# A change to a kernel

A Trainium2 kernel in raw Bass. Each change is traced through the code before it is run; then its result is given, and at the end why.

## The inputs

From the reference program:

~~~python
D_MODEL = 1024
BATCH = 1
SEQ = 256
DEPTH = 2
HEAD_DIM = 64
N_MIX_HEADS = D_MODEL // HEAD_DIM
A_Q_HEADS = N_MIX_HEADS // 2
A_KV_HEADS = 2
B_Q_HEADS = N_MIX_HEADS - A_Q_HEADS
B_KV_HEADS = 2
MIX_WIDTH = (A_Q_HEADS + B_Q_HEADS) * HEAD_DIM
QA_W = A_Q_HEADS * HEAD_DIM
KVA_W = A_KV_HEADS * HEAD_DIM
QB_W = B_Q_HEADS * HEAD_DIM
KVB_W = B_KV_HEADS * HEAD_DIM
IN_WIDTH = QA_W + 2 * KVA_W + QB_W + 2 * KVB_W
SPLITS = [QA_W, QA_W + KVA_W, QA_W + 2 * KVA_W, QA_W + 2 * KVA_W + QB_W,
          QA_W + 2 * KVA_W + QB_W + KVB_W]
BLOCK = 128
WINDOW = 128
GRID_W = 64
ROPE_THETA = 10000.0
ROPE_FREQS = HEAD_DIM // 4
PEER_HEADS = 8
PEER_NKEYS = 128
PEER_EXPERTS = PEER_NKEYS * PEER_NKEYS
PEER_DKEY = 256
PEER_TOPK = 16
PEER_CHUNK = 128
DEEPNORM_ALPHA = (2.0 * DEPTH) ** 0.25
DEEPNORM_BETA = (8.0 * DEPTH) ** -0.25
LN_EPS = 1e-5
RMS_EPS = 1e-6
NEG_INF = -1e30
DEPTH_2 = 1
MEM_LEN = 256
CONV_WIDTH = D_MODEL // 2
CONV_K = 3
ATT_HEADS = 8
KV_GROUPS = 2
def setup_inputs(seed=0):
    out = dict(first_inputs(seed))
    for name, value in second_inputs(seed + 1).items():
        if name != "x":
            out[name + "_2"] = value
    return out
def setup_inputs(seed=0):
    import zlib
    import numpy as np
    out = dict(_drawn_inputs(seed))
    spreads = {}
    factors = {'qn_g': 8.0,
     'kn_g': 7.188,
     'sink': 8.0,
     'gn_a_g': 3.714,
     'gn_b_g': 5.013,
     'pe_kc_2': 7.963}
    for name, (base, spread) in spreads.items():
        noise = np.random.default_rng([zlib.crc32(name.encode()), seed]).standard_normal(out[name].shape)
        drawn = base * np.exp(spread * noise) if base else spread * noise
        out[name] = __import__('jax').numpy.asarray(drawn.astype(out[name].dtype))
    for name, factor in factors.items():
        out[name] = (out[name] * factor).astype(out[name].dtype)
    return out
~~~

## The kernel

This version passes the check below. Parts that the changes do not touch are left out, as marked.

~~~python
import math
import numpy as np
import concourse.bass as bass
from concourse import mybir
from contextlib import ExitStack
P = 128
D = 1024
S = 256
DEPTH = 2
KB = D // P
TT = S // P
HD = 64
CW = 256
CHUNK = KB * CW
N_IN, N_O, N_WQ = 6, 4, 8
# ... lines 16 to 21 stand in the diff
NCMP = 15
CMPJ = 32
FF = 2816
NFB = FF // P
XH = 4
ALPHA = (2.0 * DEPTH) ** 0.25
NEG = -1e30
ARENA = NK * S
TAIL = 26624
SQ = 0.125
PERM = [0, 4, 1, 5, 2, 6, 3, 7]
def build(nc, A, out):
    F32, U32, I32, F32R = mybir.dt.float32, mybir.dt.uint32, mybir.dt.int32, mybir.dt.float32r
    ALU, ACT, AX = mybir.AluOpType, mybir.ActivationFunctionType, mybir.AxisListType
    MUL, ADD, SUB, MAX = ALU.mult, ALU.add, ALU.subtract, ALU.max
    ctx = ExitStack()
    with ctx:
        def sb(name, shape, dt=F32):
            return ctx.enter_context(nc.sbuf_tensor(name, shape, dt))
        def sem(name):
            return ctx.enter_context(nc.semaphore(name))
        arena = sb("arena", [P, ARENA])
# ... lines 44 to 54 left out
        ring = sb("ring", [P, 2, CHUNK])
        h = sb("h", [P, TT, D])
        wh = sb("wh", [P, 4, QW], F32R)
        wl = sb("wl", [P, 4, QW], F32R)
# ... lines 59 to 66 left out
        iota16 = sb("iota16", [P, TOPK])
# ... lines 68 to 82 left out
        s16 = region(30208, PH, 4 * TOPK)
        i16 = region(30720, PH, 4 * TOPK)
        s16c = sb("s16c", [P, 4, TOPK])
        i16c = sb("i16c", [P, 4, TOPK], U32)
        qsc = sb("qsc", [P, 2 * HD + 8])
        cand = peer_k[:, 0:2, :].rearrange("p t (i k) -> p t i k", i=1)[:, :, 0, :]
        candr = peer_k[:, 2:4, :].rearrange("p t (i k) -> p t i k", i=1)[:, :, 0, :]
        oneh = peer_k[:, 4:6, :].rearrange("p a b -> p (a b)").rearrange("p (a b) -> p a b", b=TOPK)
        t16 = sb("t16", [P, TT * TOPK])
        p16 = sb("p16", [P, TT * TOPK], U32)
        pj = sb("pj", [P, 2, TT * TOPK], U32)
        pf = sb("pf", [P, 2, TT * TOPK])
        sel = sb("sel", [P, 3, TT, PH * TOPK])
        selT = sb("selT", [P, 3, S])
# ... lines 97 to 103 stand in the diff
            return PS[:, 2 * s:2 * s + 2, :].rearrange("p a b -> p (a b)")
        acc = PS[:, 4:8, :].rearrange("p (t c) n -> p t (c n)", t=TT)
        chunk_in = [sem(f"chunk_in{s}") for s in (0, 1)]
        high_ready = [sem(f"high_ready{q}") for q in range(4)]
        parts_ready = [sem(f"parts_ready{q}") for q in range(4)]
        parts_free = [sem(f"parts_free{q}") for q in range(4)]
        xh_ready = [sem(f"xh_ready{s}") for s in (0, 1)]
        chunk_free = [sem(f"chunk_free{s}") for s in (0, 1)]
        act_full = [sem(f"act_full{s}") for s in range(4)]
        dve_full = [sem(f"dve_full{s}") for s in range(4)]
        slot_free = [sem(f"slot_free{s}") for s in range(4)]
# ... lines 115 to 128 left out
        mem_free = sem("mem_free")
        shifted_ready = sem("shifted_ready")
        probs_ready = sem("probs_ready")
        sinkarg_ready, sinkexp_ready = sem("sinkarg_ready"), sem("sinkexp_ready")
# ... lines 133 to 148 stand in the diff
        ang_ready, trig_ready = sem("ang_ready"), sem("trig_ready")
        gate_arg, gate_exp = sem("gate_arg"), sem("gate_exp")
        kb_ready = sem("kb_ready")
        hid_ready = sem("hid_ready")
# ... lines 153 to 157 left out
        dve_own, act_own, pool_own = sem("dve_own"), sem("act_own"), sem("pool_own")
# ... lines 159 to 229 left out
        def _(sp):
            def stream(src, n):
                with sp.Fori(0, n // 2) as i:
                    for s in (0, 1):
                        sp.wait_ge(chunk_free[s], 2)
                        sp.sem_inc(chunk_free[s], -2)
                        sp.dma_start(ring[:, s, :], src(2 * i + s)).then_inc(chunk_in[s], 16)
            def gain(at, *rows, block2=False):
                sp.wait_ge(gain_free[at], 1)
                sp.sem_inc(gain_free[at], -1)
                dst = (gains0, gains1, gains2)[at + block2 * at]
                for i, g in enumerate(rows):
                    sp.dma_start(dst[:, i, 0:g.shape[-1]],
                                 g.partition_broadcast(P)).then_inc(gain_in[2 * at + i], 16)
            for s in (0, 1):
                sp.sem_inc(chunk_free[s], 2)
            gain(0, A["ln_in_g"], A["ln_in_b"])
            with sp.Fori(0, DEPTH) as l:
                stream(lambda c: A["w_in"][l, c], N_IN)
                sp.wait_ge(arena_free, 1)
                sp.sem_inc(arena_free, -1)
                sp.dma_start(ropeA[:, :, :, :], A["c_ropeA"]).then_inc(rope_in, 16)
                gain(1, A["gn_g"][l])
                sp.dma_start(biasB[:, :, :, :], A["c_biasB"]).then_inc(bias_in, 16)
                sp.wait_ge(keys_free, 1)
                sp.sem_inc(keys_free, -1)
                sp.dma_start(peer_k[:, :, :], A["peer_keys"][l]).then_inc(keys_in, 16)
# ... lines 257 to 264 stand in the diff
            sp.sem_inc(arena_free, -1)
            gain(1, A["norm_mix_pre_2"], block2=True)
            for i, (dst, src) in enumerate((
                    (causal[:, :, :], A["c_causal"]), (cmpbias[:, :, :], A["c_cmpbias"]),
                    (cmpmask[:, :, :], A["c_cmpmask"]), (hmask[:, :], A["c_hmask"]),
                    (peT[:, :, :], A["pe_2"]), (convw[:, :, :], A["conv_2"]),
                    (w2k[:, :, :, :], A["w2_2"]), (invf[:, :], A["c_invf"].partition_broadcast(P)))):
                sp.dma_start(dst, src).then_inc(consts_in[i], 16)
            sp.dma_start(pos_f[:, :].bitcast(I32), A["pos_2"]).then_inc(consts_in[8], 16)
            stream(lambda c: A["w_in_2"][2 + c], N_CONV + N_PROJ2 - 2)
# ... lines 275 to 287 left out
            sp.wait_ge(chunk_free[0], 2)
            sp.sem_inc(chunk_free[0], -2)
            sp.dma_start(ring[:, 0, :], A["w_down_2"][NFB // 2 - 1]).then_inc(chunk_in[0], 16)
            sp.wait_ge(out_ready, 1)
            sp.sem_inc(out_ready, -1)
            sp.dma_start(out.rearrange("b (t p) d -> p (b t) d", p=P), h[:, :, :]).then_inc(out_done, 16)
            sp.wait_ge(out_done, 16)
        @block.gpsimd
        def _(pool):
            def own(ins):
                ins.then_inc(pool_own, 1)
                pool.wait_ge(pool_own, 1)
                pool.sem_inc(pool_own, -1)
# ... lines 301 to 319 left out
            def low_parts(n):
                def chunk(s):
                    for q in range(3):
                        pool.wait_ge(high_ready[q], 1)
                        pool.sem_inc(high_ready[q], -1)
                        pool.tensor_tensor(wl[:, q, :], ring[:, s, q * QW:(q + 1) * QW],
                                           wh[:, q, :].bitcast(F32), SUB).then_inc(
                                               parts_ready[q] if q < 2 else pool_own, 1)
                    pool.wait_ge(pool_own, 1)
                    pool.sem_inc(pool_own, -1)
                    pool.sem_inc(parts_ready[2], 1)
                    pool.sem_inc(chunk_free[s], 1)
                with pool.Fori(0, n // 2):
                    for s in (0, 1):
                        chunk(s)
                if n % 2:
                    chunk(0)
            with pool.Fori(0, DEPTH):
# ... lines 338 to 343 left out
                for t in range(TT):
# ... lines 345 to 349 left out
                    own(pool.tensor_tensor(x[:, 8:10, :], x[:, 8:10, :],
                                           qsc[:, HD:2 * HD].unsqueeze(1).to_broadcast([P, 2, HD]), MUL))
# ... lines 352 to 355 left out
                    own(pool.engine_nop())
                pool.sem_inc(rotated_ready, 1)
                power(16)
                power(16, 16)
# ... lines 360 to 376 stand in the diff
            pool.wait_ge(mem_free, 1)
            pool.sem_inc(mem_free, -1)
            pool.dma_start(memr[:, :, :], A["mem_2"][0].rearrange("(t p) d -> p t d", p=P)).then_inc(mem_in, 16)
            pool.dma_start(gainm[:, :], A["norm_mem_2"].partition_broadcast(P)).then_inc(memgain_in, 16)
            power(TT)
            power(TT)
            low_parts(4)
            power(TT)
            power(TT)
            low_parts(4)
# ... lines 387 to 394 left out
        def _(pe):
# ... lines 396 to 398 left out
            def transposes(s, full, pairs):
                pe.wait_ge(slot_free[s], 1)
                pe.sem_inc(slot_free[s], -1)
                for dst, src in pairs:
                    n = src.shape[0]
                    last = pe.transpose(dst, src, ident[0:n, 0:n])
                last.then_inc(full[s], 1)
# ... lines 406 to 412 left out
            def rows_by_chunk(s, full, width=CW):
                pe.wait_ge(slot_free[s], 1)
                pe.sem_inc(slot_free[s], -1)
                for q in range(4):
                    pe.wait_ge(parts_ready[q], 1)
                    pe.sem_inc(parts_ready[q], -1)
# ... lines 419 to 505 left out
            with pe.Fori(0, DEPTH):
# ... lines 507 to 526 left out
                def value(u, r):
                    at = 2 * (1 - u // 4) + u // 2 % 2
# ... lines 529 to 534 left out
                def key_scores(c, s):
# ... lines 536 to 542 left out
                    last.then_inc(act_full[1], 1)
# ... lines 544 to 554 left out
                def experts():
                    for j in range(2):
                        pe.wait_ge(slot_free[j], 1)
                        pe.sem_inc(slot_free[j], -1)
                        for q in (2 * j, 2 * j + 1):
                            pe.wait_ge(parts_ready[q], 1)
                            pe.sem_inc(parts_ready[q], -1)
                            for k in range(4):
                                at = 4 * (q % 2) + k
                                for i, (w, x) in enumerate(((wh, xh), (wh, xl), (wl, xh))):
                                    last = pe.matmul(PS[:, 2 * j, 0:S], w[:, q, k * P:(k + 1) * P], x[:, at, :],
                                                     start=at + i == 0, stop=at + i == 9)
# ... lines 567 to 588 stand in the diff
                                  start=True, stop=False)
                with pe.Fori(0, NPAIR - 1):
                    weigh()
                weigh(end=True)
                pe.drain().then_inc(acc_ready, 1)
# ... lines 594 to 596 left out
            loop2(N_CONV, chunk_by_cols, dve_full)
            loop2(N_PROJ2 - 2, rows_by_chunk, dve_full)
# ... lines 599 to 605 left out
            for kv in range(2):
# ... lines 607 to 610 left out
                for c in range(4):
                    s = c % 2
                    pe.wait_ge(chunk_in[s], 16)
                    pe.sem_inc(chunk_in[s], -16)
# ... lines 615 to 617 left out
                    if c < 3:
                        last.then_inc(chunk_free[s], 2)
                last.then_inc(act_full[kv], 1)
# ... lines 621 to 712 left out
        def _(act):
            def high(s, q):
                if q == 0:
                    act.wait_ge(chunk_in[s], 16)
                    act.sem_inc(chunk_in[s], -16)
                act.wait_ge(parts_free[q], 1)
                act.sem_inc(parts_free[q], -1)
                act.activation(wh[:, q, :], ring[:, s, q * QW:(q + 1) * QW], ACT.Copy).then_inc(high_ready[q], 1)
            def high_parts(n, between=None, result=None, peel=0, late=None):
                for q in range(4):
                    high(0, q)
                if between:
                    between()
                def chunk(c, s, later=True):
                    for q in range(3):
                        high(s, q)
                    if result:
                        result(c - 1, 1 - s)
                    high(s, 3)
                    if late and later:
                        late(c - 2, s)
                if peel:
                    chunk(1, 1, False)
                    chunk(2, 0)
                if n > 2:
                    with act.Fori(peel, (n - 1) // 2) as i:
                        chunk(2 * i + 1, 1)
                        chunk(2 * i + 2, 0)
                if n % 2 == 0:
                    chunk(n - 1, 1)
                if result:
                    result(n - 1, (n - 1) % 2)
                if late:
                    late(n - 2, n % 2)
                    late(n - 1, 1 - n % 2)
# ... lines 748 to 762 left out
            def attention(units, scale, sink=lambda u: False, turned=None):
                def exps(u):
# ... lines 765 to 773 left out
                    else:
                        last.then_inc(act_own, 1)
                        act.wait_ge(act_own, 1)
                        act.sem_inc(act_own, -1)
# ... lines 778 to 793 left out
            act.dma_start(h[:, :, :], A["x"][0].rearrange("(t p) d -> p t d", p=P)).then_inc(x_in, 16)
            act.dma_start(qkg[:, :, :], A["qk_g"].partition_broadcast(P)).then_inc(consts_in[20], 16)
            act.dma_start(sinks[:, :, :], A["sink"].partition_broadcast(P)).then_inc(consts_in[21], 16)
            for q in range(4):
                act.sem_inc(parts_free[q], 1)
            with act.Fori(0, DEPTH):
# ... lines 800 to 806 left out
                high_parts(N_O, to_xT)
                def scores_out(c, s):
                    act.wait_ge(act_full[1], 1)
                    act.sem_inc(act_full[1], -1)
                    act.wait_ge(scores_used, 1)
                    act.sem_inc(scores_used, -1)
                    act.activation(scc[s][:, :, :], PS[:, 2, :].rearrange("p (a n) -> p a n", a=4),
                                   ACT.Copy).then_inc(act_own, 1)
                    act.wait_ge(act_own, 1)
                    act.sem_inc(act_own, -1)
# ... lines 817 to 874 stand in the diff
                act.sem_inc(ang_ready, -1)
                act.activation(angs[:, 6, :], angs[:, 2, :], ACT.Sin)
                act.activation(angs[:, 7, :], angs[:, 3, :], ACT.Sin).then_inc(trig_ready, 1)
            def raw_out():
                for t in range(TT):
                    evac(t, kcvT[:, :, t * P:(t + 1) * P], ps2(t)[:, 0:2 * P].rearrange("p (k n) -> p k n", k=2))
                act.drain().then_inc(evac_done, 1)
            high_parts(N_CONV + N_PROJ2 - 2, to_xT_and_trig)
            high_parts(2, raw_out)
# ... lines 884 to 886 left out
            for kv in range(2):
                act.wait_ge(act_full[kv], 1)
                act.sem_inc(act_full[kv], -1)
                act.sem_inc(chunk_free[1], 2)
                act.activation(hid[0:2 * NCMP, kv, :], PS[0:2 * NCMP, 2 * kv, 0:CW],
                               ACT.Silu).then_inc(slot_free[kv], 1)
            act.drain().then_inc(hid_ready, 1)
# ... lines 894 to 896 left out
            act.drain().then_inc(evac_done, 1)
            act.wait_ge(act_full[0], 1)
            act.sem_inc(act_full[0], -1)
            act.activation(kcT[0:HD, 0:NCMP], PS[0:HD, 0, 0:NCMP], ACT.Copy)
            act.activation(kcT[HD:P, NCMP:2 * NCMP], PS[HD:P, 0, 0:NCMP], ACT.Copy).then_inc(slot_free[0], 1)
# ... lines 902 to 915 left out
            def silu(c, s):
                act.wait_ge(act_full[s], 1)
# ... lines 918 to 925 left out
        def _(dve):
            def own(ins):
                ins.then_inc(dve_own, 1)
                dve.wait_ge(dve_own, 1)
                dve.sem_inc(dve_own, -1)
            def bc(ap, *shape):
                return ap.to_broadcast([P, *shape])
# ... lines 933 to 981 left out
            def low(s, q, freed=1):
                dve.wait_ge(high_ready[q], 1)
                dve.sem_inc(high_ready[q], -1)
                part = dve.tensor_tensor(wl[:, q, :], ring[:, s, q * QW:(q + 1) * QW],
                                         wh[:, q, :].bitcast(F32), SUB)
                if q < 3:
                    part.then_inc(parts_ready[q], 1)
                else:
                    own(part)
                    dve.sem_inc(parts_ready[3], 1)
                    dve.sem_inc(chunk_free[s], freed)
            def low_parts(n):
                with dve.Fori(0, n // 2):
                    for s in (0, 1):
                        low(s, 3)
                if n % 2:
                    low(0, 3)
# ... lines 999 to 1049 left out
            with dve.Fori(0, DEPTH) as l:
# ... lines 1051 to 1069 left out
                for ab in range(2):
                    at = 640 if ab == 0 else 1408
# ... lines 1072 to 1077 left out
                def first(u, s):
# ... lines 1079 to 1083 left out
                def finish(u, s):
# ... lines 1085 to 1093 left out
                    at = 512 * ab + 256 * g
# ... lines 1095 to 1103 left out
                    if u % 4 == 3:
                        own(dve.engine_nop())
                        c = slice(16 * (1 - ab), 16 * (1 - ab) + 16)
                        dve.tensor_scalar(ve[:, c], ve[:, c], 1.0 / HD, 1e-6, MUL, ADD).then_inc(var_ready, 1)
# ... lines 1108 to 1122 left out
                with dve.Fori(0, N_O // 2) as i:
                    for s in (0, 1):
                        low(s, 3)
                        take_rows(s)
                        c = bass.ds(512 * i + 256 * s, 256)
                        dve.scalar_tensor_tensor(h[:, :, c], h[:, :, c], ALPHA,
                                                 PS[:, 2 * s:2 * s + 2, 0:CW], MUL,
                                                 ADD).then_inc(slot_free[s], 1)
# ... lines 1131 to 1152 stand in the diff
                low(0, 3)
                low(1, 3)
                with dve.Fori(0, N_WQ // 2 - 1) as i:
# ... lines 1156 to 1211 stand in the diff
                own(dve.tensor_reduce(gsm[:, :], g3, AX.X, ADD))
# ... lines 1213 to 1273 stand in the diff
            dve.sem_inc(arena_free, 1)
            rms_norm(h, tmp1, 1)
            low_xT()
            for i in range(9):
# ... lines 1278 to 1280 left out
            own(dve.tensor_tensor(a3[:, 0, :, :], bc(posv[:, :].unsqueeze(2), 3, 32),
                                  bc(invf[:, :].unsqueeze(1), 3, 32), MUL))
# ... lines 1283 to 1605 left out
~~~

## The check

Each version is built for the chip and then run in the instruction-level simulator with its race detector on. The run must end, and the outputs must be finite and agree with the reference within bounds. A version can fail by a data race, a semaphore race, a deadlock, NaN or inf, wrong values, a read of memory that it has not written, or a refusal by the build. The simulator fills memory that was never written with NaN and refuses most reads of bytes that still belong to an earlier tile.

## Change 1, to the kernel above

~~~diff
--- before.py
+++ after.py
@@ -16,6 +16,8 @@
 NK = 128
 QW = CHUNK // 4
 NPAIR = NK // 2
+N_ROUTE = 36
+N_GATE = N_ROUTE + 2
 PH, TOPK = 8, 16
 N_CONV, N_PROJ2 = 6, 6
 P2W = 1304
@@ -97,7 +99,8 @@
         gsm = sb("gsm", [P, TT * PH])
         ohA = gains0[:, 0, :].rearrange("p (s n k) -> p s n k", s=2, n=4)
         ohB = gains0[:, 1, :].rearrange("p (s n k) -> p s n k", s=2, n=4)
-        gst = sb("gst", [P, 2, 4 * NK])
+        stg = sb("stg", [P, 2, 2 * S])
+        acts = nc.dram_tensor("acts", (DEPTH, NPAIR, P, 2 * S), F32, kind="Internal").ap()
         wst = [m[:, 0:2, :] for m in (xh, xl)]
         PS = ctx.enter_context(nc.psum_tensor("PS", [P, 8, 512], F32))
         def ps2(s):
@@ -133,16 +136,18 @@
         vals_ready = sem("vals_ready")
         evac_done = sem("evac_done")
         oneh_ready = sem("oneh_ready")
-        choices_ready = sem("choices_ready")
-        gates_ready = [sem(f"gates_ready{s}") for s in (0, 1)]
-        gates_used = [sem(f"gates_used{s}") for s in (0, 1)]
+        pool_lows_done = sem("pool_lows_done")
+        acts_out = [sem(f"acts_out{s}") for s in (0, 1)]
+        acts_saved = [sem(f"acts_saved{s}") for s in (0, 1)]
+        acts_in = [sem(f"acts_in{s}") for s in (0, 1)]
+        acts_used = [sem(f"acts_used{s}") for s in (0, 1)]
+        gated_ready = [sem(f"gated_ready{j}") for j in (0, 1)]
+        cast_ready = [sem(f"cast_ready{j}") for j in (0, 1)]
         oneh_used = [sem(f"oneh_used{s}") for s in (0, 1)]
         gates_done = sem("gates_done")
-        routing_done = sem("routing_done")
         wst_ready = [sem(f"wst_ready{s}") for s in (0, 1)]
         wst_used = [sem(f"wst_used{s}") for s in (0, 1)]
         acc_ready = sem("acc_ready")
-        gelu_done = sem("gelu_done")
         smarg_ready, smexp_ready = sem("smarg_ready"), sem("smexp_ready")
         mem_in = sem("mem_in")
         memgain_in = sem("memgain_in")
@@ -257,8 +262,44 @@
                 stream(lambda c: A["w_o"][l, c], N_O)
                 gain(1, A["ln1_g"][l], A["ln1_b"][l])
                 stream(lambda c: A["peer_wq"][l, c], N_WQ)
-                stream(lambda c: A["peer_u"][l, c], NPAIR)
-                stream(lambda c: A["peer_v"][l, c], NPAIR)
+                def load_u(c, s):
+                    sp.wait_ge(chunk_free[s], 2)
+                    sp.sem_inc(chunk_free[s], -2)
+                    sp.dma_start(ring[:, s, :], A["peer_u"][l, c]).then_inc(chunk_in[s], 16)
+                def load_v(c, s):
+                    sp.wait_ge(chunk_free[s], 2)
+                    sp.sem_inc(chunk_free[s], -2)
+                    sp.dma_start(ring[:, s, :], A["peer_v"][l, c]).then_inc(chunk_in[s], 16)
+                def save_acts(c, s):
+                    sp.wait_ge(acts_out[s], 1)
+                    sp.sem_inc(acts_out[s], -1)
+                    sp.dma_start(acts[l, c], stg[:, s, :]).then_inc(acts_saved[s], 16)
+                def load_acts(c, s):
+                    sp.dma_start(stg[:, s, :], acts[l, c]).then_inc(acts_in[s], 16)
+                for c in range(3):
+                    load_u(c, c % 2)
+                with sp.Fori(0, NPAIR // 2 - 2) as i:
+                    save_acts(2 * i, 0)
+                    load_u(2 * i + 3, 1)
+                    save_acts(2 * i + 1, 1)
+                    load_u(2 * i + 4, 0)
+                save_acts(NPAIR - 4, 0)
+                load_u(NPAIR - 1, 1)
+                save_acts(NPAIR - 3, 1)
+                load_v(0, 0)
+                save_acts(NPAIR - 2, 0)
+                load_v(1, 1)
+                save_acts(NPAIR - 1, 1)
+                for s in (0, 1):
+                    sp.wait_ge(acts_saved[s], 16)
+                    sp.sem_inc(acts_saved[s], -16)
+                    load_acts(s, s)
+                with sp.Fori(1, NPAIR // 2) as i:
+                    for s in (0, 1):
+                        load_v(2 * i + s, s)
+                        sp.wait_ge(acts_used[s], 1)
+                        sp.sem_inc(acts_used[s], -1)
+                        load_acts(2 * i + s, s)
                 gain(0, A["ln2_g"][l], A["ln2_b"][l])
             stream(lambda c: A["w_in_2"][c], 2)
             sp.wait_ge(arena_free, 1)
@@ -360,17 +401,20 @@
                 low_parts(N_O)
                 power(TT)
                 low_parts(N_WQ)
-                low_parts(NPAIR)
-                pool.wait_ge(choices_ready, 1)
-                pool.sem_inc(choices_ready, -1)
-                av = arena[:, :].rearrange("p (e n) -> p n e", n=S)
-                with pool.Fori(0, S // 8) as i:
+                pool.sem_inc(pool_lows_done, 1)
+                with pool.Fori(0, N_ROUTE // 2):
                     for s in (0, 1):
-                        pool.wait_ge(gates_ready[s], 1)
-                        pool.sem_inc(gates_ready[s], -1)
-                        a = av[:, bass.ds(8 * i + 4 * s, 4), :]
-                        pool.tensor_tensor(a, a, gst[:, s, :].rearrange("p (n e) -> p n e", n=4),
-                                           MUL).then_inc(gates_used[s], 1)
+                        for q in (0, 2):
+                            pool.wait_ge(high_ready[q], 1)
+                            pool.sem_inc(high_ready[q], -1)
+                            pool.tensor_tensor(wl[:, q, :], ring[:, s, q * QW:(q + 1) * QW],
+                                               wh[:, q, :].bitcast(F32), SUB).then_inc(
+                                                   parts_ready[q] if q == 0 else pool_own, 1)
+                        pool.wait_ge(pool_own, 1)
+                        pool.sem_inc(pool_own, -1)
+                        pool.sem_inc(parts_ready[2], 1)
+                        pool.sem_inc(chunk_free[s], 1)
+                pool.sem_inc(pool_lows_done, 1)
                 power(TT)
             power(TT)
             low_parts(N_CONV + N_PROJ2)
@@ -567,22 +611,33 @@
                             if q % 2 == 0:
                                 last.then_inc(parts_free[q], 1)
                         last.then_inc(act_full[j], 1)
-                with pe.Fori(0, NPAIR):
+                def gates(s):
+                    pe.wait_ge(oneh_ready, 1)
+                    pe.sem_inc(oneh_ready, -1)
+                    pe.wait_ge(slot_free[2 + s], 1)
+                    pe.sem_inc(slot_free[2 + s], -1)
+                    for n in range(4):
+                        last = pe.matmul(PS[:, 4 + 2 * s, n * P:(n + 1) * P], ohA[:, s, n, :], ohB[:, s, n, :],
+                                         start=True, stop=True)
+                    last.then_inc(act_full[2 + s], 1)
+                with pe.Fori(0, N_GATE):
                     experts()
                 pe.wait_ge(src_ready, 1)
                 pe.sem_inc(src_ready, -1)
                 for t in range(TT):
-                    transposes(t, dve_full, [(ps2(t)[:, i * P:(i + 1) * P], sel[:, i, t, :]) for i in range(3)])
-                with pe.Fori(0, S // 8):
-                    for s in (0, 1):
-                        pe.wait_ge(oneh_ready, 1)
-                        pe.sem_inc(oneh_ready, -1)
-                        pe.wait_ge(slot_free[s], 1)
-                        pe.sem_inc(slot_free[s], -1)
-                        for n in range(4):
-                            last = pe.matmul(PS[:, 2 * s, n * P:(n + 1) * P], ohA[:, s, n, :], ohB[:, s, n, :],
-                                             start=True, stop=True)
-                        last.then_inc(act_full[s], 1)
+                    transposes(2 + t, dve_full,
+                               [(ps2(2 + t)[:, i * P:(i + 1) * P], sel[:, i, t, :]) for i in range(3)])
+                with pe.Fori(0, 6):
+                    for k in range(2):
+                        experts()
+                        for m in range(3):
+                            gates((3 * k + m) % 2)
+                with pe.Fori(0, 14):
+                    experts()
+                    for m in range(2):
+                        gates(m)
+                for s in (2, 3):
+                    pe.wait_ge(slot_free[s], 1)
                 for t in range(TT):
                     for c in range(2):
                         pe.matmul(acc[:, t, c * 512:(c + 1) * 512], identa[:, :], h[:, t, c * 512:(c + 1) * 512],
@@ -817,58 +872,90 @@
                     act.sem_inc(slot_free[1], 1)
                     act.sem_inc(scores_ready, 1)
                 high_parts(N_WQ, to_xT, lambda c, s: evac(0, qTc[:, s, :, :], halves(0), s), 1, scores_out)
-                def expert(c, s, j):
+                def expert(c, s, j, first=False):
                     act.wait_ge(act_full[j], 1)
                     act.sem_inc(act_full[j], -1)
                     act.sem_inc(parts_free[2 * j + 1], 1)
-                    act.activation(arena[:, bass.ts(2 * c + j, S)], PS[:, 2 * j, 0:S],
-                                   ACT.Gelu).then_inc(slot_free[j], 1)
-                def experts(c, s):
+                    if j == 0 and not first:
+                        act.wait_ge(acts_saved[s], 16)
+                        act.sem_inc(acts_saved[s], -16)
+                    last = act.activation(stg[:, s, j * S:(j + 1) * S], PS[:, 2 * j, 0:S], ACT.Gelu)
+                    if j == 0:
+                        last.then_inc(slot_free[0], 1)
+                    else:
+                        last.then_inc(act_own, 1)
+                        act.wait_ge(act_own, 1)
+                        act.sem_inc(act_own, -1)
+                        act.sem_inc(slot_free[1], 1)
+                        act.sem_inc(acts_out[s], 1)
+                def experts(c, s, first=False):
                     high(s, 0)
-                    expert(c - 1, 1 - s, 0)
+                    expert(c - 1, 1 - s, 0, first)
                     high(s, 1)
                     high(s, 2)
                     expert(c - 1, 1 - s, 1)
                     high(s, 3)
+                av = arena[:, :].rearrange("p (e n) -> p n e", n=S)
+                def gates_out(at, s):
+                    act.wait_ge(act_full[2 + s], 1)
+                    act.sem_inc(act_full[2 + s], -1)
+                    act.sem_inc(oneh_used[s], 1)
+                    act.activation(av[:, bass.ds(at, 4), :], PS[:, 4 + 2 * s, :].rearrange("p (n e) -> p n e", n=4),
+                                   ACT.Copy).then_inc(slot_free[2 + s], 1)
                 for q in range(4):
                     high(0, q)
-                early = TAIL // (4 * S)
-                experts(1, 1)
-                experts(2, 0)
-                with act.Fori(1, early) as i:
+                experts(1, 1, True)
+                experts(2, 0, True)
+                with act.Fori(1, N_ROUTE // 2) as i:
                     experts(2 * i + 1, 1)
                     experts(2 * i + 2, 0)
-                act.wait_ge(routing_done, 1)
-                act.sem_inc(routing_done, -1)
-                with act.Fori(early, NPAIR // 2 - 1) as i:
-                    experts(2 * i + 1, 1)
-                    experts(2 * i + 2, 0)
-                experts(NPAIR - 1, 1)
-                expert(NPAIR - 1, 1, 0)
-                expert(NPAIR - 1, 1, 1)
-                act.drain().then_inc(gelu_done, 1)
                 act.wait_ge(smarg_ready, 1)
                 act.sem_inc(smarg_ready, -1)
                 act.activation(sel[:, 2, :, :], sel[:, 2, :, :], ACT.Exp).then_inc(smexp_ready, 1)
-                for s in (0, 1):
-                    act.sem_inc(gates_used[s], 1)
-                with act.Fori(0, S // 8):
-                    for s in (0, 1):
-                        act.wait_ge(act_full[s], 1)
-                        act.sem_inc(act_full[s], -1)
-                        act.sem_inc(oneh_used[s], 1)
-                        act.wait_ge(gates_used[s], 1)
-                        act.sem_inc(gates_used[s], -1)
-                        act.activation(gst[:, s, :], PS[:, 2 * s, :], ACT.Copy).then_inc(act_own, 1)
-                        act.wait_ge(act_own, 1)
-                        act.sem_inc(act_own, -1)
-                        act.sem_inc(gates_ready[s], 1)
-                        act.sem_inc(slot_free[s], 1)
-                for s in (0, 1):
-                    act.wait_ge(gates_used[s], 1)
-                    act.sem_inc(gates_used[s], -1)
-                act.sem_inc(gates_done, 1)
-                high_parts(NPAIR)
+                experts(N_ROUTE + 1, 1)
+                experts(N_ROUTE + 2, 0)
+                with act.Fori(0, 6) as i:
+                    for k in range(2):
+                        experts(2 * i + N_GATE + 1 + k, 1 - k)
+                        for m in range(3):
+                            gates_out(24 * i + 12 * k + 4 * m, (3 * k + m) % 2)
+                with act.Fori(0, 6) as i:
+                    for k in range(2):
+                        experts(2 * i + N_GATE + 13 + k, 1 - k)
+                        for m in range(2):
+                            gates_out(16 * i + 8 * k + 144 + 4 * m, m)
+                experts(NPAIR - 1, 1)
+                for m in range(2):
+                    gates_out(S - 16 + 4 * m, m)
+                expert(NPAIR - 1, 1, 0)
+                expert(NPAIR - 1, 1, 1)
+                for m in range(2):
+                    gates_out(S - 8 + 4 * m, m)
+                act.drain().then_inc(gates_done, 1)
+                def cast(s, j, first=False):
+                    act.wait_ge(gated_ready[j], 1)
+                    act.sem_inc(gated_ready[j], -1)
+                    if not first:
+                        act.wait_ge(wst_used[j], 1)
+                        act.sem_inc(wst_used[j], -1)
+                        act.sem_inc(parts_free[2 * j + 1], 1)
+                    act.activation(wst[0][:, j, :], stg[:, s, j * S:(j + 1) * S], ACT.Copy).then_inc(cast_ready[j], 1)
+                def weights(s, first=False):
+                    high(s, 0)
+                    cast(s, 0, first)
+                    high(s, 1)
+                    high(s, 2)
+                    cast(s, 1, first)
+                    high(s, 3)
+                weights(0, True)
+                with act.Fori(0, NPAIR // 2 - 1):
+                    weights(1)
+                    weights(0)
+                weights(1)
+                for j in range(2):
+                    act.wait_ge(wst_used[j], 1)
+                    act.sem_inc(wst_used[j], -1)
+                    act.sem_inc(parts_free[2 * j + 1], 1)
             def to_xT_and_trig():
                 to_xT()
                 act.wait_ge(ang_ready, 1)
@@ -1131,22 +1218,30 @@
                 own(dve.engine_nop())
                 layer_norm(h, h, 1)
                 low_xT()
-                def best_keys(c, s):
+                def best_keys(c, s, beside=None):
                     dve.wait_ge(scores_ready, 1)
                     dve.sem_inc(scores_ready, -1)
                     for a in range(4):
                         dve.max(s16c[:, a, 0:8], scc[s][:, a, :])
                     own(dve.engine_nop())
+                    if beside:
+                        beside(0)
                     for a in range(4):
                         dve.max_index(i16c[:, a, 0:8], s16c[:, a, 0:8], scc[s][:, a, :])
                         dve.match_replace(scr[:, a, :], s16c[:, a, 0:8], scc[s][:, a, :], -3e38)
                     own(dve.engine_nop())
+                    if beside:
+                        beside(1)
                     for a in range(4):
                         dve.max(s16c[:, a, 8:16], scr[:, a, :])
                     own(dve.engine_nop())
+                    if beside:
+                        beside(2)
                     for a in range(4):
                         dve.max_index(i16c[:, a, 8:16], s16c[:, a, 8:16], scr[:, a, :])
                     own(dve.engine_nop())
+                    if beside:
+                        beside(3)
                     dve.tensor_copy(s16[:, c, :], s16c[:, :, :].rearrange("p a k -> p (a k)"))
                     own(dve.tensor_copy(i16[:, c, :], i16c[:, :, :].rearrange("p a k -> p (a k)")))
                     dve.sem_inc(scores_used, 1)
@@ -1156,56 +1251,73 @@
                     for s in (0, 1):
                         low(s, 3)
                         best_keys(2 * i + s, s)
-                best_keys(N_WQ - 2, 0)
-                best_keys(N_WQ - 1, 1)
-                with dve.Fori(0, PH // 2) as cc:
-                    for u in (0, 3):
-                        c = 2 * cc + u // 3
-                        sv = s16[:, c, :].rearrange("p (t a k) -> p t a k", t=TT, a=2)
-                        iv = i16[:, c, :].rearrange("p (t a k) -> p t a k", t=TT, a=2)
+                def low_odd(k):
+                    low(k // 2 % 2, 2 * (k % 2) + 1)
+                dve.wait_ge(pool_lows_done, 1)
+                dve.sem_inc(pool_lows_done, -1)
+                best_keys(N_WQ - 2, 0, low_odd)
+                best_keys(N_WQ - 1, 1, low_odd)
+                with dve.Fori(0, PH) as c:
+                    sv = s16[:, c, :].rearrange("p (t a k) -> p t a k", t=TT, a=2)
+                    iv = i16[:, c, :].rearrange("p (t a k) -> p t a k", t=TT, a=2)
+                    def is_one(a):
+                        own(dve.tensor_tensor(oneh[:, :, :], bc(iota16[:, :].unsqueeze(1), TT * TOPK, TOPK),
+                                              bc(pf[:, a, :].unsqueeze(2), TT * TOPK, TOPK), ALU.is_equal))
+                    def pick(a):
                         for t in range(TT):
-                            dve.tensor_tensor(cand[:, t, :].rearrange("p (i j) -> p i j", i=TOPK),
-                                              bc(sv[:, t, 0, :].unsqueeze(2), TOPK, TOPK),
-                                              bc(sv[:, t, 1, :].unsqueeze(1), TOPK, TOPK), ADD)
+                            x = oneh[:, TOPK * t:TOPK * t + TOPK, :]
+                            dve.tensor_tensor(x, x, bc(iv[:, t, a, :].unsqueeze(1), TOPK, TOPK), MUL)
                         own(dve.engine_nop())
-                        low(u % 2, 3)
-                        for t in range(TT):
-                            dve.max(t16[:, TOPK * t:TOPK * t + 8], cand[:, t, :])
-                        own(dve.engine_nop())
-                        for t in range(TT):
-                            k = TOPK * t
-                            dve.max_index(p16[:, k:k + 8], t16[:, k:k + 8], cand[:, t, :])
-                            dve.match_replace(candr[:, t, :], t16[:, k:k + 8], cand[:, t, :], -3e38)
-                        own(dve.engine_nop())
-                        for t in range(TT):
-                            dve.max(t16[:, TOPK * t + 8:TOPK * t + 16], candr[:, t, :])
-                        own(dve.engine_nop())
-                        for t in range(TT):
-                            k = TOPK * t + 8
-                            dve.max_index(p16[:, k:k + 8], t16[:, k:k + 8], candr[:, t, :])
-                        own(dve.engine_nop())
-                        low((u + 1) % 2, 3)
-                        dve.tensor_scalar(pj[:, 0, :], p16[:, :], 4, None, ALU.logical_shift_right)
-                        own(dve.tensor_scalar(pj[:, 1, :], p16[:, :], 15, None, ALU.bitwise_and))
-                        own(dve.tensor_copy(pf[:, :, :], pj[:, :, :]))
-                        for a in range(2):
-                            own(dve.tensor_tensor(oneh[:, :, :], bc(iota16[:, :].unsqueeze(1), TT * TOPK, TOPK),
-                                                  bc(pf[:, a, :].unsqueeze(2), TT * TOPK, TOPK), ALU.is_equal))
-                            for t in range(TT):
-                                x = oneh[:, TOPK * t:TOPK * t + TOPK, :]
-                                dve.tensor_tensor(x, x, bc(iv[:, t, a, :].unsqueeze(1), TOPK, TOPK), MUL)
-                            own(dve.engine_nop())
-                            own(dve.tensor_reduce(sel[:, a, :, bass.ts(c, TOPK)],
-                                                  oneh[:, :, :].rearrange("p (t k) j -> p t k j", t=TT), AX.X, ADD))
-                        low((u + 2) % 2, 3)
-                        for t in range(TT):
-                            dve.tensor_scalar(sel[:, 2, t, bass.ts(c, TOPK)], t16[:, TOPK * t:TOPK * t + TOPK],
-                                              t16[:, TOPK * t:TOPK * t + 1], None, SUB)
-                        own(dve.engine_nop())
+                    def picked(a):
+                        own(dve.tensor_reduce(sel[:, a, :, bass.ts(c, TOPK)],
+                                              oneh[:, :, :].rearrange("p (t k) j -> p t k j", t=TT), AX.X, ADD))
+                    for t in range(TT):
+                        dve.tensor_tensor(cand[:, t, :].rearrange("p (i j) -> p i j", i=TOPK),
+                                          bc(sv[:, t, 0, :].unsqueeze(2), TOPK, TOPK),
+                                          bc(sv[:, t, 1, :].unsqueeze(1), TOPK, TOPK), ADD)
+                    own(dve.engine_nop())
+                    low_odd(0)
+                    for t in range(TT):
+                        dve.max(t16[:, TOPK * t:TOPK * t + 8], cand[:, t, :])
+                    own(dve.engine_nop())
+                    low_odd(1)
+                    for t in range(TT):
+                        k = TOPK * t
+                        dve.max_index(p16[:, k:k + 8], t16[:, k:k + 8], cand[:, t, :])
+                        dve.match_replace(candr[:, t, :], t16[:, k:k + 8], cand[:, t, :], -3e38)
+                    own(dve.engine_nop())
+                    low_odd(2)
+                    for t in range(TT):
+                        dve.max(t16[:, TOPK * t + 8:TOPK * t + 16], candr[:, t, :])
+                    own(dve.engine_nop())
+                    low_odd(3)
+                    for t in range(TT):
+                        k = TOPK * t + 8
+                        dve.max_index(p16[:, k:k + 8], t16[:, k:k + 8], candr[:, t, :])
+                    own(dve.engine_nop())
+                    dve.tensor_scalar(pj[:, 0, :], p16[:, :], 4, None, ALU.logical_shift_right)
+                    own(dve.tensor_scalar(pj[:, 1, :], p16[:, :], 15, None, ALU.bitwise_and))
+                    low_odd(4)
+                    own(dve.tensor_copy(pf[:, :, :], pj[:, :, :]))
+                    is_one(0)
+                    pick(0)
+                    low_odd(5)
+                    picked(0)
+                    is_one(1)
+                    low_odd(6)
+                    pick(1)
+                    picked(1)
+                    for t in range(TT):
+                        dve.tensor_scalar(sel[:, 2, t, bass.ts(c, TOPK)], t16[:, TOPK * t:TOPK * t + TOPK],
+                                          t16[:, TOPK * t:TOPK * t + 1], None, SUB)
+                    own(dve.engine_nop())
+                    low_odd(7)
                 dve.sem_inc(keys_free, 1)
-                dve.sem_inc(routing_done, 1)
                 dve.sem_inc(smarg_ready, 1)
-                low_parts(NPAIR - 3 * PH)
+                dve.wait_ge(pool_lows_done, 1)
+                dve.sem_inc(pool_lows_done, -1)
+                for q in range(4):
+                    low(0, q, 2)
                 dve.wait_ge(smexp_ready, 1)
                 dve.sem_inc(smexp_ready, -1)
                 g3 = sel[:, 2, :, :].rearrange("p t (h k) -> p (t h) k", h=PH)
@@ -1213,61 +1325,84 @@
                 own(dve.reciprocal(gsm[:, :], gsm[:, :]))
                 own(dve.tensor_tensor(g3, g3, bc(gsm[:, :].unsqueeze(2), TT * PH, TOPK), MUL))
                 dve.sem_inc(src_ready, 1)
+                for q in range(4):
+                    low(1, q, 2)
+                for q in range(4):
+                    low(0, q, 2)
                 for t in range(TT):
-                    dve.wait_ge(dve_full[t], 1)
-                    dve.sem_inc(dve_full[t], -1)
+                    dve.wait_ge(dve_full[2 + t], 1)
+                    dve.sem_inc(dve_full[2 + t], -1)
                     dve.tensor_copy(selT[:, :, t * P:(t + 1) * P],
-                                    ps2(t)[:, 0:3 * P].rearrange("p (i n) -> p i n", i=3)).then_inc(slot_free[t], 1)
+                                    ps2(2 + t)[:, 0:3 * P].rearrange("p (i n) -> p i n", i=3)
+                                    ).then_inc(slot_free[2 + t], 1)
                 own(dve.engine_nop())
-                dve.wait_ge(gelu_done, 1)
-                dve.sem_inc(gelu_done, -1)
-                dve.sem_inc(choices_ready, 1)
-                av = arena[:, :].rearrange("p (e n) -> p n e", n=S)
-                def onehots(i, s):
-                    at = 8 * i + 4 * s
+                def onehots(at, s):
+                    dve.wait_ge(oneh_used[s], 1)
+                    dve.sem_inc(oneh_used[s], -1)
                     dve.tensor_tensor(ohB[:, s, :, :], bc(iota[:, :].unsqueeze(1), 4, P),
                                       bc(selT[:, 1, bass.ds(at, 4)].unsqueeze(2), 4, P), ALU.is_equal)
                     for n in range(4):
                         last = dve.tensor_scalar(ohA[:, s, n, :], iota[:, :], selT[:, 0, bass.ds(at + n, 1)],
                                                  selT[:, 2, bass.ds(at + n, 1)], ALU.is_equal, MUL)
                     last.then_inc(oneh_ready, 1)
-                onehots(0, 0)
-                onehots(0, 1)
-                with dve.Fori(1, S // 8) as i:
-                    for s in (0, 1):
-                        dve.wait_ge(oneh_used[s], 1)
-                        dve.sem_inc(oneh_used[s], -1)
-                        onehots(i, s)
+                for s in (0, 1):
+                    dve.sem_inc(oneh_used[s], 1)
+                with dve.Fori(0, 6) as i:
+                    for k in range(2):
+                        for m in range(3):
+                            low(1 - k, m, 2)
+                            onehots(24 * i + 12 * k + 4 * m, (3 * k + m) % 2)
+                        low(1 - k, 3, 2)
+                with dve.Fori(0, 6) as i:
+                    for k in range(2):
+                        for m in range(2):
+                            low(1 - k, m, 2)
+                            onehots(16 * i + 8 * k + 144 + 4 * m, m)
+                        low(1 - k, 2, 2)
+                        low(1 - k, 3, 2)
+                for m in range(2):
+                    low(1, m, 2)
+                    onehots(S - 16 + 4 * m, m)
+                low(1, 2, 2)
+                low(1, 3, 2)
+                for m in range(2):
+                    onehots(S - 8 + 4 * m, m)
                 for s in (0, 1):
                     dve.wait_ge(oneh_used[s], 1)
                     dve.sem_inc(oneh_used[s], -1)
                 dve.wait_ge(gates_done, 1)
                 dve.sem_inc(gates_done, -1)
-                def stage(c, j):
-                    w = arena[:, bass.ts(2 * c + j, S)]
-                    own(dve.tensor_copy(wst[0][:, j, :], w))
-                    dve.tensor_tensor(wst[1][:, j, :], w, wst[0][:, j, :].bitcast(F32),
+                def gated(c, s, j):
+                    if j == 0:
+                        dve.wait_ge(acts_in[s], 16)
+                        dve.sem_inc(acts_in[s], -16)
+                    a = stg[:, s, j * S:(j + 1) * S]
+                    dve.tensor_tensor(a, a, arena[:, bass.ts(2 * c + j, S)], MUL).then_inc(gated_ready[j], 1)
+                def stage(s, j):
+                    dve.wait_ge(cast_ready[j], 1)
+                    dve.sem_inc(cast_ready[j], -1)
+                    dve.tensor_tensor(wst[1][:, j, :], stg[:, s, j * S:(j + 1) * S], wst[0][:, j, :].bitcast(F32),
                                       SUB).then_inc(wst_ready[j], 1)
-                def weights(c, s):
-                    for j in range(2):
-                        dve.wait_ge(wst_used[j], 1)
-                        dve.sem_inc(wst_used[j], -1)
-                        dve.sem_inc(parts_free[2 * j + 1], 1)
-                        stage(c, j)
-                        low(s, 2 * j)
-                        low(s, 2 * j + 1, 2)
+                def weights(c, s, ahead=True, again=True):
+                    low(s, 0)
+                    if ahead:
+                        gated(c + 1, 1 - s, 0)
+                    stage(s, 0)
+                    low(s, 1)
+                    low(s, 2)
+                    if ahead:
+                        gated(c + 1, 1 - s, 1)
+                    stage(s, 1)
+                    low(s, 3, 2)
+                    if again:
+                        dve.sem_inc(acts_used[s], 1)
                 for j in range(2):
-                    stage(0, j)
-                    low(0, 2 * j)
-                    low(0, 2 * j + 1, 2)
+                    gated(0, 0, j)
                 with dve.Fori(0, NPAIR // 2 - 1) as i:
+                    weights(2 * i, 0)
                     weights(2 * i + 1, 1)
-                    weights(2 * i + 2, 0)
-                weights(NPAIR - 1, 1)
-                for j in range(2):
-                    dve.wait_ge(wst_used[j], 1)
-                    dve.sem_inc(wst_used[j], -1)
-                    dve.sem_inc(parts_free[2 * j + 1], 1)
+                weights(NPAIR - 2, 0, True, False)
+                weights(NPAIR - 1, 1, False, False)
                 dve.wait_ge(acc_ready, 1)
                 dve.sem_inc(acc_ready, -1)
                 layer_norm(acc, h, 0)
~~~

### Trace

1. Hunks in order.
 - Constants `N_ROUTE = 36` and `N_GATE = 38`.
 - `gst` [P, 2, 4*NK] becomes `stg` [P, 2, 2*S], the same 4 KiB per partition, and DRAM `acts` is added.
 - 7 semaphores go and 13 come.
 - SP interleaves u and v loads with saves and loads of `acts`.
 - Pool does parts 0 and 2 of 36 u chunks and no longer gates.
 - PE puts `gates` (banks 4 and 6) among `experts` (banks 0 and 2), and the `sel` transposes move to slots 2 and 3.
 - ACT writes Gelu to `stg` and gates to `arena`, and casts `wst[0]`.
 - DVE does the odd parts during routing, then all parts, the one-hots, `gated` and `stage`.

2. PE counts. `experts()` runs 38 + 6*2 + 14 = 64 times = NPAIR. `gates` runs 6*2*3 + 14*2 = 64 times = S/4. Slots go 0,1,0 then 1,0,1, so the sequence alternates and enters the second loop at 0.

3. ACT counts. High parts: chunk 0; 1, 2; `Fori(1, 18)` gives 3..36; 37, 38; the first six trips give 39..50; the next six give 51..62; then 63. Odd chunks get s=1 everywhere. `experts(39)` evacuates chunk 38 and then three gates, as PE issues them. The `at` values are 0..140, 144..236, 240, 244, 248, 252, four tokens each: all 256 columns.

4. DVE counts. `low_odd(k)` over 0..7 is (s0: q1, q3), (s1: q1, q3), twice, hence four chunks. Two `best_keys` calls use k 0..3 each, so 4 chunks, and 8 routing trips give 32: total 36, equal to Pool's. Then come chunk 36 (s0), 37 (s1), 38 (s0), 39..50, 51..62 and 63. Each chunk frees `chunk_free` by 2 in all (1+1 before chunk 36, 2 after).

5. Can Pool and DVE race on `high_ready[1]` or `parts_ready[0]`? DVE passes `pool_lows_done` after Pool's last w_q part, and again before `low(0, q, 2)` takes parts 0 and 2. The second increment needs 36 chunks, which needs DVE past its first wait, so the two cannot merge. Pool's next step is `power(TT)`, which stood between the u parts and the next weights before too; its body is left out.

6. Is there a cycle at the start of routing? `best_keys(6)` now waits for u chunk 0's high part, which ACT issues after `scores_out(7)`. That call needs an eighth credit of `scores_used`. Six `best_keys` are complete, so an initial count of 2 suffices, matching the two `scc` buffers; the initial increment is left out. With 2, `low_odd(2)` waits for chunk 1's part 1, which waits for `expert(0, 0, 0)`, which needs chunk 0's part 1, already made by `low_odd(0)`.

7. Softmax crossing. ACT finishes `experts(36)` and waits for `smarg_ready`. DVE raises it after chunk 35's last part. Chunk 36's high parts already exist, so DVE can do `low(0, q, 2)` even before Exp returns. `src_ready` lets PE transpose after chunk 37, whose parts DVE makes next. DVE does chunk 38 before `dve_full[2]`; its high parts need only PE's chunk 37. No cycle appears.

8. First gate trip. DVE: chunk 39 q0, onehots(0,0), q1, onehots(4,1), q2, then onehots(8,0) waits for `oneh_used[0]`. ACT gives that after `experts(39)`, whose highs need only chunk 38, complete on DVE. PE has onehots(0). The next trip's high parts follow `gates_out(8,0)`, and onehots(8) precedes them. The last trip works likewise. `oneh_used[s]` gets 1+32 and is consumed 32+1 times.

9. `arena` writes. `gates_out` covers all of `arena`, `s16` and `i16` included. It waits for `act_full[2+s]`, after `oneh_ready`, which DVE raises after routing has read them. `sel`, `selT` and `stg` are separate tensors. `ohA` and `ohB` are the two rows of `gains0`, and `gain(0, ...)` still follows the v loads.

10. PSUM. Transposes use 384 columns of banks 4 and 6, and DVE frees slots 2 and 3 before the gate matmuls. `acc` spans banks 4..7; PE first waits for `slot_free[s]` of 2 and 3. That count is 0 from the last gate until ACT's last read completes, and the undecremented 1 is the idle value. The Trainium skill's PSUM page forbids two engines in one bank and quadrant at once; experts' banks 0 and 2 are apart from these.

11. SP order. Loads 0, 1, 2; trips i=0..29 save 0..59 and load 3..62; then save 60, load 63, save 61, v0, save 62, v1, save 63. Load c follows save c-3, whose data ACT finishes in `experts(c-2)`. v1 waits for chunk 63's parts, which need expert 62 but not save 63. ACT's wait before expert 62 covers save 60, already issued.

12. Is DRAM `acts` read before it lands? The Trainium skill's DMA page says a queue does not order a read after a write; the completion semaphore does. SP waits only for saves 62 and 63. Saves 0..61 were waited for by ACT through `acts_saved[s]` before expert c+2, which precedes `acts_out` and SP's later steps. SP's waits on the same semaphores follow ACT's decrement for saves 60 and 61. The chain holds, for `stg` overwrites too.

13. v phase, first trip. DVE `gated(0,0,j)`, low q0, `gated(1,1,0)` and `stage(0,0)`. ACT casts after `gated_ready`; `stage` waits for `cast_ready`. `gated_ready[0]` can reach 2 before ACT's first decrement. Both increments come from DVE in order, and the first already covers the bytes that the first cast reads. The old `onehots(0, 0)` and `onehots(0, 1)` likewise raised `oneh_ready` to 2 under PE's waits. Thus no foreign increment can satisfy the wait.

14. Middle and last. `acts_used` rises for chunks 0..61 and SP waits 62 times. It is raised after `low(s, 3, 2)`'s own wait, hence after `stage` has read. `gated(c+1)` waits for `acts_in`, whose load follows `acts_used` of c-1. ACT casts 1+62+1 = 64 chunks. `wst_used` is consumed 63 times plus the final one, and `parts_free[1]` is raised before `high(s, 1)` needs it. `wst` aliases `xh` and `xl`, whose last reader, expert 63, finished before ACT's casts.

15. Values and legality. `av[p, n, e]` sits at e*S+n, and `gated` multiplies row 2c+j by `stg` half j: the same product as before. ACT reads PSUM and writes SBUF fp32, Pool touches SBUF only, and ACT's Copy already writes fp32r in `wh`. `act.drain()` raises `gates_done` before DVE reads `arena`.

16. Weighing. Every count matches and each new wait has its partner. The riskiest new access is the `acts` round trip through DRAM with reused `stg`, closed by `act.wait_ge(acts_saved[s], 16)` and SP's two final waits. What remains is the unseen initial `scores_used` (a deadlock if 1) and how strictly the detector treats `gated_ready` at 2. The forecast is a pass.

Verdict before the run: it passes the check (chance of passing: 80 in 100).

### Result

The version passed the check. It also gave the right result on a Trainium2 chip.

## Why change 1 passed

A near version failed with a semaphore race:

~~~text
SemaphoreRace: DVE (I-7027) waits for semaphore $102 high_ready0 >= 1 but is not ordered after Pool (I-818) (decremented it to 0), which can make it false again: on hardware the wait may pass before that, after it, or never.
~~~

From that version to this one:

~~~diff
--- before.py
+++ after.py
@@ -137,4 +137,5 @@
         evac_done = sem("evac_done")
         oneh_ready = sem("oneh_ready")
+        pool_lows_done = sem("pool_lows_done")
         acts_out = [sem(f"acts_out{s}") for s in (0, 1)]
         acts_saved = [sem(f"acts_saved{s}") for s in (0, 1)]
@@ -401,4 +402,5 @@
                 power(TT)
                 low_parts(N_WQ)
+                pool.sem_inc(pool_lows_done, 1)
                 with pool.Fori(0, N_ROUTE // 2):
                     for s in (0, 1):
@@ -413,4 +415,5 @@
                         pool.sem_inc(parts_ready[2], 1)
                         pool.sem_inc(chunk_free[s], 1)
+                pool.sem_inc(pool_lows_done, 1)
                 power(TT)
             power(TT)
@@ -1251,4 +1254,6 @@
                 def low_odd(k):
                     low(k // 2 % 2, 2 * (k % 2) + 1)
+                dve.wait_ge(pool_lows_done, 1)
+                dve.sem_inc(pool_lows_done, -1)
                 best_keys(N_WQ - 2, 0, low_odd)
                 best_keys(N_WQ - 1, 1, low_odd)
@@ -1310,4 +1315,6 @@
                 dve.sem_inc(keys_free, 1)
                 dve.sem_inc(smarg_ready, 1)
+                dve.wait_ge(pool_lows_done, 1)
+                dve.sem_inc(pool_lows_done, -1)
                 for q in range(4):
                     low(0, q, 2)
@@ -1377,5 +1384,5 @@
                     dve.tensor_tensor(wst[1][:, j, :], stg[:, s, j * S:(j + 1) * S], wst[0][:, j, :].bitcast(F32),
                                       SUB).then_inc(wst_ready[j], 1)
-                def weights(c, s, ahead=True):
+                def weights(c, s, ahead=True, again=True):
                     low(s, 0)
                     if ahead:
@@ -1388,5 +1395,5 @@
                     stage(s, 1)
                     low(s, 3, 2)
-                    if ahead:
+                    if again:
                         dve.sem_inc(acts_used[s], 1)
                 for j in range(2):
@@ -1395,6 +1402,6 @@
                     weights(2 * i, 0)
                     weights(2 * i + 1, 1)
-                weights(NPAIR - 2, 0)
-                weights(NPAIR - 1, 1, False)
+                weights(NPAIR - 2, 0, True, False)
+                weights(NPAIR - 1, 1, False, False)
                 dve.wait_ge(acc_ready, 1)
                 dve.sem_inc(acc_ready, -1)
~~~

The weakest place is the handover of `high_ready[q]` between two takers. In `low_parts(N_WQ)` Pool consumes q 0, 1 and 2. In the routing loop it consumes 0 and 2 while DVE takes 1 and 3 through `low_odd`. From `low(0, q, 2)` on, DVE takes all four. ACT's increment of `high_ready[q]` does not say whom it is for.

The near version lacks every `pool_lows_done` line. Its message says DVE waits for `high_ready0` "but is not ordered after Pool (I-818) (decremented it to 0)". DVE takes part 0 here first in `low(0, q, 2)`, so the pair is likely that wait and Pool's decrement in the `N_ROUTE` loop. Pool's `pool.sem_inc(pool_lows_done, 1)` after the loop, with DVE's second `dve.wait_ge(pool_lows_done, 1)`, supplies the order. The first pair stands at the handover of `high_ready[1]` after w_q, where DVE was already ordered after Pool's decrement through `parts_ready[1]`, `act_full[0]` and `scores_ready`. The rule comes from the message: a wait must be ordered after another engine's earlier decrement that can make it false.

The two increments cannot merge, since Pool's 36 chunks need DVE's odd parts, which follow DVE's first wait.

The last hunks mend a separate count: with `if ahead:` DVE raised `acts_used` 63 times against SP's 62 waits. The message does not show that fault; its effect alone is not run.

The trace in hindsight. The forecast was right. Step 5 decided it: it asked whether Pool and DVE race on the shared semaphores, closed that with both `pool_lows_done` pairs, and showed that their increments cannot merge. Step 14's 62 rises against 62 waits covers the other line that the near version had wrong. Step 5 on `power(TT)`, the handover back to Pool, and step 6 on the initial `scores_used` rested on left-out lines. Step 9 took `s16` and `i16` to lie in `arena`, though `region` is not printed. The pass settles in the checker the doubts kept in step 16: `scores_used` brings no deadlock, and `gated_ready` at 2 is accepted. The chip run gave the right result as well.

To carry over. When a change splits the consumption of a counting semaphore between two engines by phase, check at each switch that the new taker's first wait is ordered after the old taker's last decrement, and that a second handover increment on one semaphore is ordered after the first wait or after the increment that this wait counted.
